# A change to a kernel

A Trainium2 kernel in raw Bass. Each change is traced through the code before it is run; then its result is given, and at the end why.

## The inputs

From the reference program:

~~~python
D_MODEL = 2048
BATCH = 1
SEQ = 512
DEPTH = 2
CHUNK = 64
Q_BLOCK = 128
PLE_DIM = 256
HEAD_DIM = 128
N_HEADS_FOX = D_MODEL // HEAD_DIM
EXPAND = 128
N_HEADS_HG = D_MODEL // EXPAND
HG_V_DIM = D_MODEL // N_HEADS_HG
EPS = 1e-6
NEG = -1e30
kernel_name = "fox_hgrn2_interleaved_sandwich_ple"
_drawn_inputs = setup_inputs
def setup_inputs(seed: int = 0) -> dict:
    key = jax.random.key(seed)
    ks = jax.random.split(key, 16)
    D, H = D_MODEL, N_HEADS_FOX
    n_fox = (DEPTH + 1) // 2
    n_hg = DEPTH // 2
    nrm = lambda k, shape, fan: jax.random.normal(k, shape, jnp.float32) * fan ** -0.5
    gain = lambda k, shape: 1.0 + 0.05 * jax.random.normal(k, shape, jnp.float32)
    return {
        "x": jax.random.normal(ks[0], (BATCH, SEQ, D), jnp.float32),
        "p": jax.random.normal(ks[1], (DEPTH, BATCH, SEQ, PLE_DIM), jnp.float32),
        "w_in_fox": nrm(ks[2], (n_fox, D, 4 * D + H), D),
        "b_f_fox": jax.random.uniform(ks[3], (n_fox, H), jnp.float32, 1.0, 4.0),
        "g_q_fox": gain(ks[4], (n_fox, HEAD_DIM)),
        "g_k_fox": gain(ks[5], (n_fox, HEAD_DIM)),
        "w_out_fox": nrm(ks[6], (n_fox, D, D), D),
        "w_in_hg": nrm(ks[7], (n_hg, D, 4 * D), D),
        "lb_logits": 0.1 * jax.random.normal(ks[8], (DEPTH, D), jnp.float32),
        "g_o_hg": gain(ks[9], (n_hg, HG_V_DIM)),
        "w_out_hg": nrm(ks[10], (n_hg, D, D), D),
        "pre_norm": gain(ks[11], (DEPTH, D)),
        "post_norm": gain(ks[12], (DEPTH, D)),
        "w_pe": nrm(ks[13], (DEPTH, PLE_DIM, D), PLE_DIM),
        "w_pg": nrm(ks[14], (DEPTH, D, D), D),
    }
def setup_inputs(seed=0):
    import zlib
    import numpy as np
    out = dict(_drawn_inputs(seed))
    spreads = {}
    factors = {'lb_logits': 8.0}
    for name, (base, spread) in spreads.items():
        noise = np.random.default_rng([zlib.crc32(name.encode()), seed]).standard_normal(out[name].shape)
        drawn = base * np.exp(spread * noise) if base else spread * noise
        out[name] = __import__('jax').numpy.asarray(drawn.astype(out[name].dtype))
    for name, factor in factors.items():
        out[name] = (out[name] * factor).astype(out[name].dtype)
    return out
~~~

## The kernel

This version passes the check below. Parts that the changes do not touch are left out, as marked.

~~~python
from contextlib import ExitStack
import concourse.bass as bass
from concourse import mybir
F32 = mybir.dt.float32
F32R = mybir.dt.float32r
U8 = mybir.dt.uint8
ALU = mybir.AluOpType
ACT = mybir.ActivationFunctionType
AX = mybir.AxisListType
P = 128
S = 512
D = 2048
KT = D // P
TB = S // P
H = D // P
PLE = 256
PK = PLE // P
EPS = 1e-6
NEG = -1e30
LEVELS = 7
UB = 8
UPT = KT // UB
PE_UNITS = PK * KT // UB
RAW, RING = 2, 4
NORM_LAG = 3
HI_AHEAD, LO_AHEAD = 3, 2
U_PE = 0
U_F = U_PE + 2 * PE_UNITS
U_FOX = U_F + UPT
U_OUT = [U_FOX + 4 * UPT * H, 0]
U_PG = [U_OUT[0] + UPT * KT, 0]
U_HG = U_PG[0] + UPT * KT
U_OUT[1] = U_HG + 4 * UPT * H
U_PG[1] = U_OUT[1] + UPT * KT
U_END = U_PG[1] + UPT * KT
T_PE = 0
T_F = T_PE + 2 * KT
T_FOX = T_F + 1
T_OUT = [T_FOX + 4 * H, 0]
T_PG = [T_OUT[0] + KT, 0]
T_HG = T_PG[0] + KT
T_OUT[1] = T_HG + 4 * H
T_PG[1] = T_OUT[1] + KT
N_HG = T_FOX + 4 * H
FOX_FILL = {0: [(0, 0, 8)], 1: [(1, 0, 4)], 3: [(1, 4, 8)], 4: [(2, 0, 7)], 5: [(3, 0, 2)], 6: [(3, 2, 5)],
            7: [(3, 5, 7)]}
HG_FILL = {0: [(0, 0, 3)], 1: [(0, 3, 6)], 2: [(0, 6, 8)], 3: [(1, 0, 3)], 4: [(1, 3, 6)], 5: [(1, 6, 8)],
           6: [(2, 0, 3)], 7: [(2, 3, 6)], 8: [(2, 6, 7), (3, 0, 1)], 9: [(3, 1, 4)], 10: [(3, 4, 6)], 12: [(3, 6, 7)]}
FOX_HI = {0: (0, 2, []), 1: (2, 8, [3]), 2: (8, 15, []), 3: (0, 0, [4]), 5: (0, 0, [5])}
FOX_LO = {0: (0, 2, []), 1: (2, 6, []), 2: (6, 9, []), 3: (9, 11, [2]), 4: (11, 15, [3]), 6: (0, 0, [4]),
          7: (0, 0, [5])}
HG_HI = {0: (0, 6, []), 1: (6, 10, [3]), 2: (10, 15, []), 3: (0, 0, [4]), 5: (0, 0, [5])}
HG_LO = {0: (0, 6, []), 1: (6, 8, [2]), 2: (8, 11, [3]), 3: (11, 15, []), 4: (0, 0, [4]), 5: (0, 0, [5])}
G_PRE, G_POST, G_LB, G_Q, G_K, G_O, G_ROWS = 0, 2 * KT, 4 * KT, 6 * KT, 6 * KT + 1, 6 * KT + 2, 6 * KT + 3
def trunk(nc, x, p, w_in_fox, b_f_fox, g_q_fox, g_k_fox, w_out_fox, w_in_hg, lb_logits, g_o_hg,
          w_out_hg, pre_norm, post_norm, w_pe, w_pg, c_ident, c_causal, c_levels, out):
    pe_scr = nc.dram_tensor("pe_scr", (2 * KT, P, S), F32, kind="Internal").ap()
    c_scr = nc.dram_tensor("c_scr", (H, S), F32, kind="Internal").ap()
    def rows_of(w):
        return w.rearrange("(k p) n -> p k n", p=P)
# ... lines 61 to 66 left out
    with ctx:
        def sb(name, shape, dt=F32):
            return ctx.enter_context(nc.sbuf_tensor(name, shape, dt))
        def sem(name):
            return ctx.enter_context(nc.semaphore(name))
        ctx.enter_context(nc.allow_non_contiguous_dma(reason="one column of forget biases"))
        hT = sb("hT", [P, KT, S])
        xhi = sb("xhi", [P, KT, S], F32R)
        xlo = sb("xlo", [P, KT, S], F32R)
        yT = sb("yT", [P, KT, S])
# ... lines 77 to 81 left out
        ones = sb("ones", [P, P])
        causal = sb("causal", [P, P])
        levels = sb("levels", [P, LEVELS, S // 2], U8)
        gcol = sb("gcol", [P, P])
# ... lines 86 to 91 left out
        def wk(i, n=1):
            return work[:, i * S:(i + n) * S]
# ... lines 94 to 99 left out
        sq2, acc = [wk(5), wk(6)], wk(13)
        tg2, pe2, hout2, ostage2 = [wk(0), wk(1)], [wk(2), wk(3)], [wk(7), wk(8)], [wk(9), wk(10)]
# ... lines 102 to 107 left out
        FR = slice(P - 32, P)
        bank = [ctx.enter_context(nc.psum_tensor(f"bank{i}", [P, S], F32)) for i in range(8)]
        w_loaded = [sem(f"w_loaded{i}") for i in range(RAW)]
        hi_done, lo_done, w_used = sem("hi_done"), sem("lo_done"), sem("w_used")
        embed_done, tile_out = sem("embed_done"), sem("tile_out")
        xhi_done, x_ready = sem("xhi_done"), sem("x_ready")
        acc_zero, sq_done, acc_step = sem("acc_zero"), sem("sq_done"), sem("acc_step")
        norm_done, norm_rms, norm_ready = sem("norm_done"), sem("norm_rms"), sem("norm_ready")
        y_ready, yo_ready, yn_ready, hn_ready = sem("y_ready"), sem("yo_ready"), sem("yn_ready"), sem("hn_ready")
        tg_ready, h_new = sem("tg_ready"), sem("h_new")
# ... lines 118 to 143 left out
        def wait(eng, s, value):
            if not (isinstance(value, int) and value <= 0):
                eng.wait_ge(s, value)
        def end_of(k):
            return 2 * UPT - 1 if isinstance(k, int) and k == 0 else UPT * k + UPT
        def loop(eng, first, last, body):
            with eng.Fori(first, last) as i:
                body(i)
# ... lines 152 to 154 left out
            def load(u, i, per, src, k=UB):
                n = u + per * i
                if not isinstance(n, int) or n >= RAW:
                    sp.wait_ge(lo_done, n - RAW + 1)
                dst = raw[:, u % RAW, :].rearrange("p (k n) -> p k n", k=k)
                sp.dma_start(dst, src).then_inc(w_loaded[u % RAW], 16)
            def tile_units(u, i, per, w, col):
                for j in range(UPT):
                    load(u + j, i, per, w[:, UB * j:UB * (j + 1), bass.ds(col, P)])
# ... lines 164 to 175 left out
            def fox_head(n):
                for j in range(4):
                    tile_units(U_FOX + UPT * j, n - 1, 4 * UPT, wf, n * P + (j * D - P))
            def hg_head(n):
                for j, part in enumerate((2, 1, 0, 3)):
                    tile_units(U_HG + UPT * j, n - 1, 4 * UPT, wh, n * P + (part * D - P))
            def square(u, w):
                def pair(i):
                    for j in range(2):
                        tile_units(u + UPT * j, i, 2 * UPT, w, (2 * i + j) * P)
                for m in range(2 * UPT):
                    half, j = m // 2, m % 2
                    load(u + m, 0, 0, w[:, UB * half:UB * (half + 1), j * P:(j + 1) * P])
                loop(sp, 2, KT // 2 + 1, lambda i: pair(i - 1))
# ... lines 190 to 196 left out
        def _(pool):
# ... lines 198 to 200 left out
            def load_x(k, slot):
                if not (isinstance(k, int) and k < 4):
                    pool.wait_ge(x_turned, k - 3)
                pool.dma_start(xstage[slot].rearrange("p (t n) -> p t n", t=TB),
                               x_tok[:, :, bass.ds(k * P, P)]).then_inc(x_in[slot], 16)
# ... lines 206 to 211 left out
            def embed_unit(i, j, loads=True):
                if loads:
                    for m in range(2):
                        load_x(4 * i + 2 * j + m + 4, 2 * j + m)
                for f in range(4):
                    pool.wait_ge(tile_out, 8 * i + 4 * j + f + 1)
                    pool.dma_start(pe_scr[8 * i + 4 * j + f], pe_tile[f]).then_inc(pe_stored[f], 16)
# ... lines 219 to 224 left out
            def decay_row(g):
                if not isinstance(g, int):
                    pool.wait_ge(negm_ready, TB * g)
                pool.dma_start(ckb, c_scr[bass.ds(g, 1), :].to_broadcast([P, S])).then_inc(ck_in, 16)
                pool.wait_ge(ck_in, 16 * g + 16)
                pool.tensor_tensor(ckm.rearrange("p (t n) -> p t n", t=TB),
                                   ckb.rearrange("p (t n) -> p t n", t=TB),
                                   causal[:, :].unsqueeze(1).to_broadcast([P, TB, P]),
                                   ALU.subtract).then_inc(ckm_ready, 1)
            pool.wait_ge(const_in, 32)
            pool.wait_ge(f_ln, 2)
            pool.wait_ge(cq_ready, 1)
            decay_row(0)
            loop(pool, 1, H, decay_row)
            for lay in range(2):
                def add_h(k, lay=lay):
                    pool.wait_ge(yn_ready, KT * lay + k + 1)
                    pool.tensor_tensor(hT[:, k], hT[:, k], yT[:, k], ALU.add).then_inc(hn_ready, 1)
                loop(pool, 0, KT, add_h)
                def load_pe(i, lay=lay):
                    for j in range(2):
                        if not isinstance(i, int):
                            pool.wait_ge(h_new, KT * lay + 2 * i + j - 1)
                        pool.dma_start(pe2[j], pe_scr[KT * lay + 2 * i + j]).then_inc(pe_in[j], 16)
                def store_out(i):
                    for j in range(2):
                        pool.wait_ge(out_staged, 2 * i + j + 1)
                        pool.dma_start(out_tok[:, :, bass.ds((2 * i + j) * P, P)],
                                       ostage2[j].rearrange("p (t n) -> p t n", t=TB)).then_inc(out_stored[j], 16)
# ... lines 254 to 260 left out
                    def turn(i):
                        load_pe(i)
                        store_out(i - 1)
# ... lines 264 to 268 left out
        def _(act):
            def split(u, i=0, per=0):
                n = u + per * i
                if isinstance(n, int) and n >= U_END:
                    return
                act.wait_ge(w_loaded[u % RAW], 16 * (u // RAW + 1) + (16 * per // RAW) * i)
                wait(act, w_used, n - RING + 1)
                act.activation(whi[:, u % RING].rearrange("p k n -> p (k n)"), raw[:, u % RAW, :],
                               ACT.Copy).then_inc(hi_done, 1)
            def split_x(src, scale_at=None, ready=None, base=0):
                def one(k):
                    if ready is not None:
                        act.wait_ge(ready, base + k + 1)
                    scale = 1.0 if scale_at is None else gcol[:, bass.ds(scale_at + k, 1)]
                    act.activation(xhi[:, k], src[:, k], ACT.Copy, scale=scale).then_inc(xhi_done, 1)
                loop(act, 0, KT, one)
            def split_y(lay, k):
                act.wait_ge(y_ready, KT * lay + k + 1)
                act.activation(xhi[:, k], yT[:, k], ACT.Copy).then_inc(xhi_done, 1)
            def token_rms(stage):
                act.wait_ge(norm_done, stage + 1)
                act.activation(rinv[:, :], bank[7][:, :], ACT.Sqrt, bias=eps_c, scale=1.0 / D).then_inc(norm_rms, 1)
            act.wait_ge(g_turned, 1)
            act.activation(gcol[:, 0:G_ROWS], bank[7][:, 0:G_ROWS], ACT.Copy).then_inc(g_ready, 1)
            for n in range(2 * PK):
                act.wait_ge(pt_p, n + 1)
                act.activation(xhi[:, KT - 2 * PK + n], bank[2 + n][:, :], ACT.Copy).then_inc(phi_done, 1)
            for u in range(HI_AHEAD):
                split(u)
            act.wait_ge(p_ready, 2 * PK)
            def take_x(k, slot):
                act.wait_ge(x_turned, k + 1)
                act.activation(hT[:, k], bank[2 + slot][:, :], ACT.Copy).then_inc(h_ready, 1)
                wait(act, acc_step, k - 1)
                act.activation(sq2[slot], bank[2 + slot][:, :], ACT.Square).then_inc(sq_done, 1)
            def split_h(k):
                act.wait_ge(h_ready, k + 1)
                act.activation(xhi[:, k], hT[:, k], ACT.Copy,
                               scale=gcol[:, G_PRE + k:G_PRE + k + 1]).then_inc(xhi_done, 1)
            act.wait_ge(lb_sem, 2)
            act.activation(lbc[:, 0:2], lbc[:, 0:2], ACT.Exp).then_inc(lb_exp, 1)
            for u in range(2 * PE_UNITS):
                split(U_PE + u + HI_AHEAD)
                for slot in range(2):
                    take_x(2 * u + slot, slot)
                split_h(u)
            for k in range(2 * PE_UNITS, KT):
                if k == KT - 2 * PK:
                    act.wait_ge(w_used, U_F)
                split_h(k)
            split(U_F + HI_AHEAD)
            token_rms(0)
            split(U_F + 1 + HI_AHEAD)
            act.wait_ge(f_pre, 1)
            act.activation(fa[FR, :], fl[FR, :], ACT.Abs).then_inc(f_exp, 1)
            act.wait_ge(f_exp, 1)
            act.activation(fa[FR, :], fa[FR, :], ACT.Exp, scale=-1.0).then_inc(f_exp, 1)
            act.wait_ge(f_exp, 2)
            act.activation(fa[FR, :], fa[FR, :], ACT.Ln, bias=one_c[FR, :]).then_inc(f_ln, 1)
            def fox_head(h, proj=True, attn=True, first=False, fill=None):
                g = h - 1
                for u in range(4 * UPT):
# ... lines 331 to 334 left out
                    if first and u == 4:
                        act.wait_ge(f_turned, 1)
                        act.activation(cq[:, :, :], bank[6][:, 0:TB * 32].rearrange("p (t n) -> p t n", t=TB),
                                       ACT.Copy).then_inc(cq_ready, 1)
                        for n in range(4):
                            act.wait_ge(pe_stored[n], 16 * (KT // 2))
# ... lines 341 to 368 left out
            def hg_head(h, proj=True, attn=True, first=False, fill=None):
                g = h - 1
                for u in range(4 * UPT):
# ... lines 372 to 392 left out
                    if attn and u == 6:
                        act.wait_ge(ostat_done, g + 1)
                        act.activation(osq, bank[7][:, :], ACT.Sqrt, bias=eps_c, scale=1.0 / P).then_inc(orms_ready, 1)
                    if proj and u == 7:
                        act.wait_ge(tile_out, N_HG + 4 * h + 3)
                        act.activation(tq_t, q_t, ACT.Tanh).then_inc(tq_ready, 1)
            for lay, head in enumerate((fox_head, hg_head)):
                head(0, attn=False, first=True)
                loop(act, 1, H, head)
                def fill(u, lay=lay):
                    first, last, units = (FOX_HI, HG_HI)[lay].get(u, (0, 0, []))
                    for k in range(first, last):
                        split_y(lay, k)
                    for m in units:
                        split(U_OUT[lay] + m)
                act.wait_ge(w_used, U_OUT[lay])
                head(H, proj=False, fill=fill)
                split_y(lay, KT - 1)
                split(U_OUT[lay] + 2 * UPT + 2)
                def out_pair(i, lay=lay):
                    for j in range(2):
                        if not isinstance(i, int):
                            for m in range(UPT):
                                split(U_OUT[lay] + UPT * j + m + HI_AHEAD, i, 2 * UPT)
                        k = 2 * i + j
                        act.wait_ge(yo_ready, KT * lay + k + 1)
                        if not isinstance(i, int):
                            act.wait_ge(acc_step, KT * (2 * lay + 1) + k - 1)
                        act.activation(sq2[j], yT[:, k], ACT.Square).then_inc(sq_done, 1)
                out_pair(0)
                loop(act, 1, KT // 2, out_pair)
                split(U_PG[lay] + HI_AHEAD)
                token_rms(2 * lay + 1)
                split_x(hT, ready=hn_ready, base=KT * lay)
                for m in range(HI_AHEAD + 1, HI_AHEAD + 2 * UPT):
                    split(U_PG[lay] + m)
                def gate_pair(i, lay=lay):
                    for j in range(2):
                        k = 2 * i + j
                        if not (isinstance(i, int) and i == 0):
                            for m in range(UPT):
                                split(U_PG[lay] + UPT * j + m + HI_AHEAD, i, 2 * UPT)
                        act.wait_ge(w_used, U_PG[lay] + end_of(k))
                        if not isinstance(i, int):
                            act.wait_ge(h_new, KT * lay + k - 1)
                        act.activation(tg2[j], bank[T_PG[lay] % 2 ^ j][:, :], ACT.Tanh, scale=0.5).then_inc(tg_ready, 1)
                        if lay == 0:
                            act.wait_ge(h_new, k + 1)
                            if not isinstance(i, int):
                                act.wait_ge(acc_step, 2 * KT + k - 1)
                            act.activation(sq2[j], hT[:, k], ACT.Square).then_inc(sq_done, 1)
                        elif not (isinstance(k, int) and k == 0):
                            stage_out(k - 1, 1 - j)
                def stage_out(k, slot):
                    act.wait_ge(outT_done, k + 1)
                    if not isinstance(k, int):
                        if slot == 0:
                            act.wait_ge(out_stored[0], 8 * k)
                        else:
                            act.wait_ge(out_stored[1], 8 * k - 8)
                    elif k >= 2:
                        act.wait_ge(out_stored[slot], 16 * (k // 2))
                    act.activation(ostage2[slot], bank[2 + slot][:, :], ACT.Copy).then_inc(out_staged, 1)
                gate_pair(0)
                if lay == 0:
                    loop(act, 1, KT // 2, gate_pair)
                    act.wait_ge(w_used, U_HG)
                    split_x(hT, scale_at=G_PRE + KT)
                else:
                    gate_pair(1)
                    loop(act, 2, KT // 2 - 1, gate_pair)
                    gate_pair(KT // 2 - 1)
                    stage_out(KT - 1, 1)
        @block.vector
        def _(dve):
            steps = {"fixed": 0, "turn": None}
            def link(ins):
                ins.then_inc(v_step, 1)
                steps["fixed"] += 1
                turn = steps["turn"]
                dve.wait_ge(v_step, steps["fixed"] if turn is None else steps["fixed"] + turn)
            def linked_loop(first, last, links, body):
                start = steps["fixed"]
                with dve.Fori(first, last) as i:
                    steps["turn"] = links * (i - first)
                    body(i)
                    steps["turn"] = None
                assert steps["fixed"] == start + links, steps["fixed"] - start
                steps["fixed"] = start + links * (last - first)
            def split(u, i=0, per=0):
                n = u + per * i
                if isinstance(n, int) and n >= U_END:
                    return
                dve.wait_ge(hi_done, n + 1)
                wait(dve, w_used, n - RING + 1)
                dve.tensor_tensor(wlo[:, u % RING].rearrange("p k n -> p (k n)"), raw[:, u % RAW, :],
                                  whi[:, u % RING].rearrange("p k n -> p (k n)").bitcast(F32),
                                  ALU.subtract).then_inc(lo_done, 1)
            def split_one(stage, src, k):
                dve.wait_ge(xhi_done, KT * stage + k + 1)
                dve.tensor_tensor(xlo[:, k], src[:, k], xhi[:, k].bitcast(F32), ALU.subtract).then_inc(x_ready, 1)
            def split_scaled(stage, scale_at):
                def one(k):
                    dve.wait_ge(xhi_done, KT * stage + k + 1)
                    dve.scalar_tensor_tensor(xlo[:, k], hT[:, k], gcol[:, bass.ds(scale_at + k, 1)],
                                             xhi[:, k].bitcast(F32), ALU.mult, ALU.subtract).then_inc(x_ready, 1)
                loop(dve, 0, KT, one)
            def zero_acc():
                link(dve.memset(acc, 0.0))
            def add_square(k, stage, slot):
                dve.wait_ge(sq_done, KT * stage + k + 1)
                wait(dve, acc_step, KT * stage + k)
                dve.tensor_tensor(acc, acc, sq2[slot], ALU.add).then_inc(acc_step, 1)
            def token_rinv(stage):
                dve.wait_ge(norm_rms, stage + 1)
                dve.reciprocal(rinv[:, :], rinv[:, :]).then_inc(norm_ready, 1)
                dve.wait_ge(norm_ready, stage + 1)
            def take_tile(t0, used, dst, halve=False):
                dve.wait_ge(w_used, used)
                src = bank[t0 % 2][:, :]
                if halve:
                    dve.scalar_tensor_tensor(dst, src, 0.5, rinv[:, :], ALU.mult, ALU.mult).then_inc(tile_out, 1)
                else:
                    dve.tensor_tensor(dst, src, rinv[:, :], ALU.mult).then_inc(tile_out, 1)
            dve.memset(small[:, 2:3], 0.0)
            dve.memset(ones[:, :], 1.0).then_inc(const_set, 1)
            dve.memset(eps_c, EPS)
            dve.memset(one_c, 1.0)
            dve.memset(acc, 0.0)
            link(dve.memset(small[:, 3:4], 0.0))
            for n in range(2 * PK):
                dve.wait_ge(phi_done, n + 1)
                dve.tensor_tensor(xlo[:, KT - 2 * PK + n], bank[2 + n][:, :],
                                  xhi[:, KT - 2 * PK + n].bitcast(F32), ALU.subtract).then_inc(p_ready, 1)
            for u in range(LO_AHEAD):
                split(u)
# ... lines 529 to 542 left out
            lower, upper = lbc[:, 4], lbc[:, 5]
            def split_h(k):
                dve.wait_ge(xhi_done, k + 1)
                dve.scalar_tensor_tensor(xlo[:, k], hT[:, k], gcol[:, G_PRE + k:G_PRE + k + 1],
                                         xhi[:, k].bitcast(F32), ALU.mult, ALU.subtract).then_inc(x_ready, 1)
            for u in range(2 * PE_UNITS):
                split(U_PE + u + LO_AHEAD)
                for f in range(4):
                    if f < 3:
                        dve.wait_ge(embed_done, 3 * u + f + 1)
                    else:
                        dve.wait_ge(w_used, u + 1)
                    wait(dve, pe_stored[f], 16 * u)
                    dve.tensor_copy(pe_tile[f], bank[embed_banks[f]][:, :]).then_inc(tile_out, 1)
                    if f == 1 and u:
                        add_square(2 * u - 1, 0, 1)
                    if f == 3:
                        add_square(2 * u, 0, 0)
                split_h(u)
            add_square(KT - 1, 0, 1)
            for k in range(2 * PE_UNITS, KT):
                split_h(k)
            split(U_F + LO_AHEAD)
            token_rinv(0)
            split(U_F + 1 + LO_AHEAD)
            dve.wait_ge(const_in, 32)
# ... lines 569 to 573 left out
            link(dve.memset(fone, 1.0))
            dve.wait_ge(w_used, U_F + UPT)
            dve.tensor_tensor(fl[FR, :], bank[T_F % 2][FR, :], rinv[FR, :], ALU.mult).then_inc(tile_out, 1)
            dve.wait_ge(tile_out, T_F + 1)
            dve.wait_ge(bias_in, 16)
            dve.tensor_scalar(fl[FR, :], fl[FR, :], bf_c[FR, :], None, ALU.add).then_inc(f_pre, 1)
            dve.wait_ge(f_ln, 1)
            dve.scalar_tensor_tensor(fl[FR, :], fl[FR, :], 0.0, fa[FR, :], ALU.min, ALU.subtract).then_inc(f_ln, 1)
            dve.wait_ge(f_ln, 2)
            dve.tensor_tensor_scan(fc[FR, :], fone[FR, :], fl[FR, :], 0.0, ALU.mult, ALU.add).then_inc(f_cum, 1)
            def fox_head(h, proj=True, attn=True, fill=None):
                g = h - 1
                for u in range(4 * UPT):
# ... lines 587 to 634 left out
            def score_of(t):
                return {0: bank[6][:, 384:512], 1: bank[7][:, 0:256], 2: bank[6][:, 0:384], 3: bank[5][:, :]}[t]
            def pairs(tile, n):
                return tile.rearrange("p (b e n) -> p b e n", e=2, n=n)
            def tree_of(lv):
                if lv == 0:
                    return f_t
                at = S - (S >> (lv - 1))
                return tree[:, at:at + (S >> lv)]
            def hg_head(h, proj=True, attn=True, first=False, fill=None):
# ... lines 645 to 661 left out
                for u in range(4 * UPT):
# ... lines 663 to 715 left out
                    if attn and u == 7:
                        dve.wait_ge(hg_tz, g + 1)
                        link(dve.scalar_tensor_tensor(tz_t, tz_t, 1.0, z_t, ALU.add, ALU.mult))
                        dve.tensor_tensor(yT[:, g], o_t, tz_t, ALU.mult).then_inc(y_ready, 1)
            for lay, (head, links) in enumerate(((fox_head, 4), (hg_head, 6))):
                if lay:
                    head(0, attn=False, first=True)
                else:
                    head(0, attn=False)
                linked_loop(1, H, links, head)
                def fill(u, lay=lay):
                    first, last, units = (FOX_LO, HG_LO)[lay].get(u, (0, 0, []))
                    for k in range(first, last):
                        split_one(3 * lay + 1, yT, k)
                    for m in units:
                        split(U_OUT[lay] + m)
                head(H, proj=False, fill=fill)
                split_one(3 * lay + 1, yT, KT - 1)
                zero_acc()
                def out_pair(i, lay=lay):
                    for j in range(2):
                        k = 2 * i + j
                        if not isinstance(i, int):
                            for m in range(UPT):
                                split(U_OUT[lay] + UPT * j + m + LO_AHEAD, i, 2 * UPT)
                        dve.wait_ge(w_used, U_OUT[lay] + end_of(k))
                        dve.tensor_copy(yT[:, k], bank[T_OUT[lay] % 2 ^ j][:, :]).then_inc(yo_ready, 1)
                        add_square(k, 2 * lay + 1, j)
                out_pair(0)
                loop(dve, 1, KT // 2, out_pair)
                for m in range(LO_AHEAD, 2 * UPT):
                    split(U_PG[lay] + m)
                token_rinv(2 * lay + 1)
                def scale_y(k, lay=lay):
                    dve.scalar_tensor_tensor(yT[:, k], yT[:, k], gcol[:, bass.ds(G_POST + KT * lay + k, 1)],
                                             rinv[:, :], ALU.mult, ALU.mult).then_inc(yn_ready, 1)
                def scale_and_split(k, lay=lay):
                    scale_y(k)
                    split_one(3 * lay + 2, hT, k - NORM_LAG)
                for k in range(NORM_LAG):
                    scale_y(k)
                loop(dve, NORM_LAG, KT, scale_and_split)
                for k in range(KT - NORM_LAG, KT):
                    split_one(3 * lay + 2, hT, k)
                for m in range(2 * UPT, LO_AHEAD + 2 * UPT):
                    split(U_PG[lay] + m)
                if lay == 0:
                    zero_acc()
                def gate_pair(i, lay=lay):
                    for j in range(2):
                        k = 2 * i + j
                        if not (isinstance(i, int) and i == 0):
                            for m in range(UPT):
                                split(U_PG[lay] + UPT * j + m + LO_AHEAD, i, 2 * UPT)
                        dve.wait_ge(tg_ready, KT * lay + k + 1)
                        dve.wait_ge(pe_in[j], 16 * (KT // 2) * lay + 16 * i + 16)
                        link(dve.scalar_tensor_tensor(tg2[j], tg2[j], 1.0, pe2[j], ALU.add, ALU.mult))
                        if lay and not isinstance(i, int):
                            dve.wait_ge(outT_done, k - 1)
                        dst = hout2[j] if lay else hT[:, k]
                        dve.scalar_tensor_tensor(dst, tg2[j], 0.5, hT[:, k], ALU.mult, ALU.add).then_inc(h_new, 1)
                        if lay == 0:
                            add_square(k, 2, j)
                gate_pair(0)
                if lay == 0:
                    linked_loop(1, KT // 2, 2, gate_pair)
                    split_scaled(3, G_PRE + KT)
                else:
                    linked_loop(1, KT // 2 - 1, 2, gate_pair)
                    dve.wait_ge(outT_done, KT - 2)
                    gate_pair(KT // 2 - 1)
        @block.tensor
        def _(pe):
            def product(dst, u, b, k, first, last):
                hi, lo = whi[:, u % RING, b], wlo[:, u % RING, b]
                pe.matmul(dst, hi, xhi[:, k], start=first, stop=False)
                pe.matmul(dst, hi, xlo[:, k], start=False, stop=False)
                return pe.matmul(dst, lo, xhi[:, k], start=False, stop=last)
            def unit(u, i, per, t0, t, half, freed=tile_out, stage=None, mid=None):
                pe.wait_ge(lo_done, u + per * i + 1)
                if half == 0:
                    wait(pe, freed, t - 1)
                for b in range(UB):
                    k = UB * half + b
                    if stage is not None:
                        pe.wait_ge(x_ready, KT * stage + k + 1)
                    ins = product(bank[t0 % 2][:, :], u, b, k, k == 0, k == KT - 1)
                    if b == UB // 2 - 1 and mid is not None:
                        mid()
                ins.then_inc(w_used, 1)
            def piece(u0, t0, stage, m, first, last):
                half, j = m // 2, m % 2
                if first == 0:
                    pe.wait_ge(lo_done, u0 + m + 1)
                for b in range(first, last):
                    k = UB * half + b
                    pe.wait_ge(x_ready, KT * stage + k + 1)
                    ins = product(bank[(t0 + j) % 2][:, :], u0 + m, b, k, k == 0, k == KT - 1)
                    if b == UB - 1:
                        ins.then_inc(w_used, 1)
            def turn(dst, src, n, ins=None):
                for t in range(n):
                    ins = pe.transpose(dst[:, t * P:(t + 1) * P], src[:, t * P:(t + 1) * P], ident[:, :])
                return ins
            def sum_squares(stage):
                pe.wait_ge(acc_step, KT * (stage + 1))
                pe.matmul(bank[7][:, :], ones[:, :], acc, start=True, stop=True).then_inc(norm_done, 1)
            pe.wait_ge(gvec_in, 112)
            pe.transpose(bank[7][:, 0:G_ROWS], grow[0:G_ROWS, :], ident[0:G_ROWS, 0:G_ROWS]).then_inc(g_turned, 1)
            for i in range(2):
                pe.wait_ge(p_in[i], 16)
                for k in range(PK):
                    for t in range(TB):
# ... lines 829 to 833 left out
            def turn_x(k):
                pe.wait_ge(x_in[k % 4], 16 * (k // 4) + 16)
                wait(pe, sq_done, k - 1)
                turn(bank[2 + k % 2], xstage[k % 4], TB).then_inc(x_turned, 1)
            for u in range(2 * PE_UNITS):
                i, j = u // PE_UNITS, u % PE_UNITS
                pe.wait_ge(lo_done, u + 1)
                for f in range(4):
                    wait(pe, tile_out, 4 * u + f - 3)
                    for k in range(PK):
                        at = KT - 2 * PK + PK * i + k
# ... lines 845 to 851 left out
            def turn_c():
                pe.wait_ge(f_cum, 1)
                for t in range(TB):
                    ins = pe.transpose(bank[6][:, 32 * t:32 * (t + 1)], fc[FR, t * P:(t + 1) * P], ident[FR, FR])
                ins.then_inc(f_turned, 1)
# ... lines 857 to 899 left out
            def hg_head(h, proj=True, attn=True, first=False, fill=None):
                g = h - 1
                def level(lv):
                    n = 1 << lv
                    pe.wait_ge(level_ready, (LEVELS + 1) * g + lv + 1)
                    if lv >= 2:
                        pe.wait_ge(att_ready, LEVELS * g + lv - 1)
                    for t in range(TB):
                        rhs = q_t[:, t * P:(t + 1) * P].rearrange("p (b e n) -> p b e n", e=2, n=n)[:, :, 1]
                        dst = bank[2 + lv % 2][:, t * P // 2:(t + 1) * P // 2].rearrange("p (b n) -> p b n", n=n)
                        ins = pe.matmul(dst, k_t[:, t * P:(t + 1) * P], rhs, start=True, stop=True)
                    ins.then_inc(level_done, 1)
                def slot(n):
# ... lines 913 to 942 left out
                    if n == 12:
                        pe.wait_ge(osq_ready, g + 1)
                        pe.matmul(bank[7][:, :], ones[:, :], osq, start=True, stop=True).then_inc(ostat_done, 1)
                for u in range(4 * UPT):
                    if attn:
# ... lines 948 to 959 left out
            for lay, head in enumerate((fox_head, hg_head)):
                head(0, attn=False, first=True)
                loop(pe, 1, H, head)
                def fill(n, lay=lay):
                    for m, b0, b1 in (FOX_FILL, HG_FILL)[lay].get(n, []):
                        if (m, b0) == (1, 0):
                            pe.wait_ge(tile_out, (T_FOX, N_HG)[lay] + 4 * H)
                        piece(U_OUT[lay], T_OUT[lay], 3 * lay + 1, m, b0, b1)
                head(H, proj=False, fill=fill)
                for m in (2, 3):
                    piece(U_OUT[lay], T_OUT[lay], 3 * lay + 1, m, UB - 1, UB)
                def out_pair(i, lay=lay):
                    for j in range(2):
                        for half in range(UPT):
                            unit(U_OUT[lay] + UPT * j + half, i, 2 * UPT, T_OUT[lay] + j,
                                 2 * i + j + KT * lay, half, freed=yo_ready)
                loop(pe, 1, KT // 2, out_pair)
                sum_squares(2 * lay + 1)
                for m in (0, 2):
                    for b in range(UB):
                        for j in range(2):
                            piece(U_PG[lay], T_PG[lay], 3 * lay + 2, m + j, b, b + 1)
                def gate_pair(i, lay=lay):
                    for j in range(2):
                        k = 2 * i + j
                        for half in range(UPT):
                            unit(U_PG[lay] + UPT * j + half, i, 2 * UPT, T_PG[lay] + j,
                                 k + KT * lay, half, freed=tg_ready)
                            if lay:
                                if isinstance(i, int) and j == 0:
                                    turn_out(half, half)
                                elif half == 0:
                                    turn_out(k - 1, 1 - j)
                def turn_out(k, slot):
                    pe.wait_ge(h_new, KT + k + 1)
                    wait(pe, out_staged, k - 1)
                    turn(bank[2 + slot], hout2[slot], TB).then_inc(outT_done, 1)
                if lay == 0:
# ... lines 998 to 1002 left out
_INS = ["x", "p", "w_in_fox", "b_f_fox", "g_q_fox", "g_k_fox", "w_out_fox", "w_in_hg", "lb_logits", "g_o_hg",
        "w_out_hg", "pre_norm", "post_norm", "w_pe", "w_pg"]
def kernel(**inputs):
# ... lines 1006 to 1020 left out
    for name in _INS + list(consts):
        a = consts[name] if name in consts else _np.ascontiguousarray(inputs[name])
        arrays[f"in_{name}_dram"] = a
        args.append(nc.dram_tensor(f"in_{name}_dram", a.shape, _mybir.dt.from_np(a.dtype), kind="ExternalInput").ap())
    args.append(nc.dram_tensor("out_0_dram", (1, S, D), _mybir.dt.float32, kind="ExternalOutput").ap())
# ... lines 1026 to 1029 left out
~~~

## The check

Each version is built for the chip and then run in the instruction-level simulator with its race detector on. The run must end, and the outputs must be finite and agree with the reference within bounds. A version can fail by a data race, a semaphore race, a deadlock, NaN or inf, wrong values, a read of memory that it has not written, or a refusal by the build. The simulator fills memory that was never written with NaN and refuses most reads of bytes that still belong to an earlier tile. The race detector takes semaphore waits and drains, with what follows from them, as order. Queue order serves between TensorE's matmuls and transposes, except in the row-tile case below; on another engine it does not order a compute instruction's write after an earlier compute instruction's read, whatever the distance. It also counts as data races, when nothing orders them, two engines on one PSUM bank and 32-partition quadrant, reads included; two matmuls from different row tiles of one tiling mode into one bank and quadrant; and two Pool instructions in which different Q7 cores both read or both write the same 16 partitions, the cores being counted from each operand's start partition. A wait on an engine's compute instruction covers its earlier compute instructions. Most reads of SBUF or PSUM bytes last written under another tensor's name are refused, padding included.

## Change 1, to the kernel above

~~~diff
--- before.py
+++ after.py
@@ -23,6 +23,7 @@
 PE_UNITS = PK * KT // UB
 RAW, RING = 2, 4
 NORM_LAG = 3
+GATE_BANKS = [4, 5]
 HI_AHEAD, LO_AHEAD = 3, 2
 U_PE = 0
 U_F = U_PE + 2 * PE_UNITS
@@ -47,10 +48,9 @@
 HG_FILL = {0: [(0, 0, 3)], 1: [(0, 3, 6)], 2: [(0, 6, 8)], 3: [(1, 0, 3)], 4: [(1, 3, 6)], 5: [(1, 6, 8)],
            6: [(2, 0, 3)], 7: [(2, 3, 6)], 8: [(2, 6, 7), (3, 0, 1)], 9: [(3, 1, 4)], 10: [(3, 4, 6)], 12: [(3, 6, 7)]}
 FOX_HI = {0: (0, 2, []), 1: (2, 8, [3]), 2: (8, 15, []), 3: (0, 0, [4]), 5: (0, 0, [5])}
-FOX_LO = {0: (0, 2, []), 1: (2, 6, []), 2: (6, 9, []), 3: (9, 11, [2]), 4: (11, 15, [3]), 6: (0, 0, [4]),
-          7: (0, 0, [5])}
+FOX_LO = {3: [2], 4: [3], 6: [4], 7: [5]}
 HG_HI = {0: (0, 6, []), 1: (6, 10, [3]), 2: (10, 15, []), 3: (0, 0, [4]), 5: (0, 0, [5])}
-HG_LO = {0: (0, 6, []), 1: (6, 8, [2]), 2: (8, 11, [3]), 3: (11, 15, []), 4: (0, 0, [4]), 5: (0, 0, [5])}
+HG_LO = {1: [2], 2: [3], 4: [4], 5: [5]}
 G_PRE, G_POST, G_LB, G_Q, G_K, G_O, G_ROWS = 0, 2 * KT, 4 * KT, 6 * KT, 6 * KT + 1, 6 * KT + 2, 6 * KT + 3
 def trunk(nc, x, p, w_in_fox, b_f_fox, g_q_fox, g_k_fox, w_out_fox, w_in_hg, lb_logits, g_o_hg,
           w_out_hg, pre_norm, post_norm, w_pe, w_pg, c_ident, c_causal, c_levels, out):
@@ -237,6 +237,11 @@
             decay_row(0)
             loop(pool, 1, H, decay_row)
             for lay in range(2):
+                def split_y(k, lay=lay):
+                    pool.wait_ge(xhi_done, KT * (3 * lay + 1) + k + 1)
+                    pool.tensor_tensor(xlo[:, k], yT[:, k], xhi[:, k].bitcast(F32),
+                                       ALU.subtract).then_inc(x_ready, 1)
+                loop(pool, 0, KT - 1, split_y)
                 def add_h(k, lay=lay):
                     pool.wait_ge(yn_ready, KT * lay + k + 1)
                     pool.tensor_tensor(hT[:, k], hT[:, k], yT[:, k], ALU.add).then_inc(hn_ready, 1)
@@ -275,13 +280,16 @@
                 wait(act, w_used, n - RING + 1)
                 act.activation(whi[:, u % RING].rearrange("p k n -> p (k n)"), raw[:, u % RAW, :],
                                ACT.Copy).then_inc(hi_done, 1)
-            def split_x(src, scale_at=None, ready=None, base=0):
+            def split_h(lay, first, last, scaled=False):
                 def one(k):
-                    if ready is not None:
-                        act.wait_ge(ready, base + k + 1)
-                    scale = 1.0 if scale_at is None else gcol[:, bass.ds(scale_at + k, 1)]
-                    act.activation(xhi[:, k], src[:, k], ACT.Copy, scale=scale).then_inc(xhi_done, 1)
-                loop(act, 0, KT, one)
+                    if not scaled:
+                        act.wait_ge(hn_ready, KT * lay + k + 1)
+                    scale = gcol[:, bass.ds(G_PRE + KT + k, 1)] if scaled else 1.0
+                    act.activation(xhi[:, k], hT[:, k], ACT.Copy, scale=scale).then_inc(xhi_done, 1)
+                if last - first == 1:
+                    one(first)
+                else:
+                    loop(act, first, last, one)
             def split_y(lay, k):
                 act.wait_ge(y_ready, KT * lay + k + 1)
                 act.activation(xhi[:, k], yT[:, k], ACT.Copy).then_inc(xhi_done, 1)
@@ -301,7 +309,7 @@
                 act.activation(hT[:, k], bank[2 + slot][:, :], ACT.Copy).then_inc(h_ready, 1)
                 wait(act, acc_step, k - 1)
                 act.activation(sq2[slot], bank[2 + slot][:, :], ACT.Square).then_inc(sq_done, 1)
-            def split_h(k):
+            def split_x(k):
                 act.wait_ge(h_ready, k + 1)
                 act.activation(xhi[:, k], hT[:, k], ACT.Copy,
                                scale=gcol[:, G_PRE + k:G_PRE + k + 1]).then_inc(xhi_done, 1)
@@ -311,11 +319,11 @@
                 split(U_PE + u + HI_AHEAD)
                 for slot in range(2):
                     take_x(2 * u + slot, slot)
-                split_h(u)
+                split_x(u)
             for k in range(2 * PE_UNITS, KT):
                 if k == KT - 2 * PK:
                     act.wait_ge(w_used, U_F)
-                split_h(k)
+                split_x(k)
             split(U_F + HI_AHEAD)
             token_rms(0)
             split(U_F + 1 + HI_AHEAD)
@@ -411,35 +419,40 @@
                 split(U_OUT[lay] + 2 * UPT + 2)
                 def out_pair(i, lay=lay):
                     for j in range(2):
-                        if not isinstance(i, int):
+                        if not (isinstance(i, int) and i == 0):
                             for m in range(UPT):
                                 split(U_OUT[lay] + UPT * j + m + HI_AHEAD, i, 2 * UPT)
                         k = 2 * i + j
                         act.wait_ge(yo_ready, KT * lay + k + 1)
-                        if not isinstance(i, int):
-                            act.wait_ge(acc_step, KT * (2 * lay + 1) + k - 1)
+                        if not (isinstance(i, int) and i == 0):
+                            act.wait_ge(acc_step, (KT - 1) * (2 * lay + 1) + k - 1)
                         act.activation(sq2[j], yT[:, k], ACT.Square).then_inc(sq_done, 1)
                 out_pair(0)
                 loop(act, 1, KT // 2, out_pair)
                 split(U_PG[lay] + HI_AHEAD)
                 token_rms(2 * lay + 1)
-                split_x(hT, ready=hn_ready, base=KT * lay)
-                for m in range(HI_AHEAD + 1, HI_AHEAD + 2 * UPT):
-                    split(U_PG[lay] + m)
-                def gate_pair(i, lay=lay):
+                split_h(lay, 0, KT - 2)
+                for m in (1, 2):
+                    split(U_PG[lay] + HI_AHEAD + m)
+                    split_h(lay, KT - 3 + m, KT - 2 + m)
+                split(U_PG[lay] + HI_AHEAD + 3)
+                def gate_pair(i, lay=lay, last=False):
                     for j in range(2):
                         k = 2 * i + j
                         if not (isinstance(i, int) and i == 0):
                             for m in range(UPT):
                                 split(U_PG[lay] + UPT * j + m + HI_AHEAD, i, 2 * UPT)
                         act.wait_ge(w_used, U_PG[lay] + end_of(k))
-                        if not isinstance(i, int):
+                        if not (isinstance(i, int) and i == 0):
                             act.wait_ge(h_new, KT * lay + k - 1)
-                        act.activation(tg2[j], bank[T_PG[lay] % 2 ^ j][:, :], ACT.Tanh, scale=0.5).then_inc(tg_ready, 1)
+                        src = bank[GATE_BANKS[j] if isinstance(i, int) and i == 0 else T_PG[lay] % 2 ^ j]
+                        act.activation(tg2[j], src[:, :], ACT.Tanh, scale=0.5).then_inc(tg_ready, 1)
+                        if last and j == 1:
+                            split_h(lay, 0, 3, scaled=True)
                         if lay == 0:
                             act.wait_ge(h_new, k + 1)
-                            if not isinstance(i, int):
-                                act.wait_ge(acc_step, 2 * KT + k - 1)
+                            if not (isinstance(i, int) and i == 0):
+                                act.wait_ge(acc_step, 2 * (KT - 1) + k - 1)
                             act.activation(sq2[j], hT[:, k], ACT.Square).then_inc(sq_done, 1)
                         elif not (isinstance(k, int) and k == 0):
                             stage_out(k - 1, 1 - j)
@@ -455,9 +468,9 @@
                     act.activation(ostage2[slot], bank[2 + slot][:, :], ACT.Copy).then_inc(out_staged, 1)
                 gate_pair(0)
                 if lay == 0:
-                    loop(act, 1, KT // 2, gate_pair)
-                    act.wait_ge(w_used, U_HG)
-                    split_x(hT, scale_at=G_PRE + KT)
+                    loop(act, 1, KT // 2 - 1, gate_pair)
+                    gate_pair(KT // 2 - 1, last=True)
+                    split_h(lay, 3, KT, scaled=True)
                 else:
                     gate_pair(1)
                     loop(act, 2, KT // 2 - 1, gate_pair)
@@ -491,17 +504,19 @@
             def split_one(stage, src, k):
                 dve.wait_ge(xhi_done, KT * stage + k + 1)
                 dve.tensor_tensor(xlo[:, k], src[:, k], xhi[:, k].bitcast(F32), ALU.subtract).then_inc(x_ready, 1)
-            def split_scaled(stage, scale_at):
+            def split_scaled(stage, scale_at, first, last):
                 def one(k):
                     dve.wait_ge(xhi_done, KT * stage + k + 1)
                     dve.scalar_tensor_tensor(xlo[:, k], hT[:, k], gcol[:, bass.ds(scale_at + k, 1)],
                                              xhi[:, k].bitcast(F32), ALU.mult, ALU.subtract).then_inc(x_ready, 1)
-                loop(dve, 0, KT, one)
+                loop(dve, first, last, one)
             def zero_acc():
                 link(dve.memset(acc, 0.0))
             def add_square(k, stage, slot):
+                if isinstance(k, int) and k == KT - 1:
+                    return
                 dve.wait_ge(sq_done, KT * stage + k + 1)
-                wait(dve, acc_step, KT * stage + k)
+                wait(dve, acc_step, (KT - 1) * stage + k)
                 dve.tensor_tensor(acc, acc, sq2[slot], ALU.add).then_inc(acc_step, 1)
             def token_rinv(stage):
                 dve.wait_ge(norm_rms, stage + 1)
@@ -559,7 +574,6 @@
                     if f == 3:
                         add_square(2 * u, 0, 0)
                 split_h(u)
-            add_square(KT - 1, 0, 1)
             for k in range(2 * PE_UNITS, KT):
                 split_h(k)
             split(U_F + LO_AHEAD)
@@ -724,25 +738,24 @@
                     head(0, attn=False)
                 linked_loop(1, H, links, head)
                 def fill(u, lay=lay):
-                    first, last, units = (FOX_LO, HG_LO)[lay].get(u, (0, 0, []))
-                    for k in range(first, last):
-                        split_one(3 * lay + 1, yT, k)
-                    for m in units:
+                    for m in (FOX_LO, HG_LO)[lay].get(u, []):
                         split(U_OUT[lay] + m)
                 head(H, proj=False, fill=fill)
+                dve.wait_ge(x_ready, KT * (3 * lay + 1) + KT - 1)
                 split_one(3 * lay + 1, yT, KT - 1)
                 zero_acc()
                 def out_pair(i, lay=lay):
                     for j in range(2):
                         k = 2 * i + j
-                        if not isinstance(i, int):
+                        if not (isinstance(i, int) and i == 0):
                             for m in range(UPT):
                                 split(U_OUT[lay] + UPT * j + m + LO_AHEAD, i, 2 * UPT)
                         dve.wait_ge(w_used, U_OUT[lay] + end_of(k))
                         dve.tensor_copy(yT[:, k], bank[T_OUT[lay] % 2 ^ j][:, :]).then_inc(yo_ready, 1)
                         add_square(k, 2 * lay + 1, j)
                 out_pair(0)
-                loop(dve, 1, KT // 2, out_pair)
+                loop(dve, 1, KT // 2 - 1, out_pair)
+                out_pair(KT // 2 - 1)
                 for m in range(LO_AHEAD, 2 * UPT):
                     split(U_PG[lay] + m)
                 token_rinv(2 * lay + 1)
@@ -757,11 +770,11 @@
                 loop(dve, NORM_LAG, KT, scale_and_split)
                 for k in range(KT - NORM_LAG, KT):
                     split_one(3 * lay + 2, hT, k)
-                for m in range(2 * UPT, LO_AHEAD + 2 * UPT):
-                    split(U_PG[lay] + m)
+                    if k >= KT - 2:
+                        split(U_PG[lay] + 2 * UPT + k - KT + 2)
                 if lay == 0:
                     zero_acc()
-                def gate_pair(i, lay=lay):
+                def gate_pair(i, lay=lay, last=False):
                     for j in range(2):
                         k = 2 * i + j
                         if not (isinstance(i, int) and i == 0):
@@ -774,12 +787,15 @@
                             dve.wait_ge(outT_done, k - 1)
                         dst = hout2[j] if lay else hT[:, k]
                         dve.scalar_tensor_tensor(dst, tg2[j], 0.5, hT[:, k], ALU.mult, ALU.add).then_inc(h_new, 1)
+                        if last and j == 1:
+                            split_scaled(3, G_PRE + KT, 0, 3)
                         if lay == 0:
                             add_square(k, 2, j)
                 gate_pair(0)
                 if lay == 0:
-                    linked_loop(1, KT // 2, 2, gate_pair)
-                    split_scaled(3, G_PRE + KT)
+                    linked_loop(1, KT // 2 - 1, 2, gate_pair)
+                    gate_pair(KT // 2 - 1, last=True)
+                    split_scaled(3, G_PRE + KT, 3, KT)
                 else:
                     linked_loop(1, KT // 2 - 1, 2, gate_pair)
                     dve.wait_ge(outT_done, KT - 2)
@@ -803,14 +819,14 @@
                     if b == UB // 2 - 1 and mid is not None:
                         mid()
                 ins.then_inc(w_used, 1)
-            def piece(u0, t0, stage, m, first, last):
+            def piece(u0, banks, stage, m, first, last):
                 half, j = m // 2, m % 2
                 if first == 0:
                     pe.wait_ge(lo_done, u0 + m + 1)
                 for b in range(first, last):
                     k = UB * half + b
                     pe.wait_ge(x_ready, KT * stage + k + 1)
-                    ins = product(bank[(t0 + j) % 2][:, :], u0 + m, b, k, k == 0, k == KT - 1)
+                    ins = product(bank[banks[j]][:, :], u0 + m, b, k, k == 0, k == KT - 1)
                     if b == UB - 1:
                         ins.then_inc(w_used, 1)
             def turn(dst, src, n, ins=None):
@@ -818,8 +834,10 @@
                     ins = pe.transpose(dst[:, t * P:(t + 1) * P], src[:, t * P:(t + 1) * P], ident[:, :])
                 return ins
             def sum_squares(stage):
-                pe.wait_ge(acc_step, KT * (stage + 1))
-                pe.matmul(bank[7][:, :], ones[:, :], acc, start=True, stop=True).then_inc(norm_done, 1)
+                pe.wait_ge(acc_step, (KT - 1) * (stage + 1))
+                pe.matmul(bank[7][:, :], ones[:, :], acc, start=True, stop=False)
+                pe.wait_ge(sq_done, KT * (stage + 1))
+                pe.matmul(bank[7][:, :], ones[:, :], sq2[1], start=False, stop=True).then_inc(norm_done, 1)
             pe.wait_ge(gvec_in, 112)
             pe.transpose(bank[7][:, 0:G_ROWS], grow[0:G_ROWS, :], ident[0:G_ROWS, 0:G_ROWS]).then_inc(g_turned, 1)
             for i in range(2):
@@ -964,10 +982,10 @@
                     for m, b0, b1 in (FOX_FILL, HG_FILL)[lay].get(n, []):
                         if (m, b0) == (1, 0):
                             pe.wait_ge(tile_out, (T_FOX, N_HG)[lay] + 4 * H)
-                        piece(U_OUT[lay], T_OUT[lay], 3 * lay + 1, m, b0, b1)
+                        piece(U_OUT[lay], [T_OUT[lay] % 2, T_OUT[lay] % 2 ^ 1], 3 * lay + 1, m, b0, b1)
                 head(H, proj=False, fill=fill)
                 for m in (2, 3):
-                    piece(U_OUT[lay], T_OUT[lay], 3 * lay + 1, m, UB - 1, UB)
+                    piece(U_OUT[lay], [T_OUT[lay] % 2, T_OUT[lay] % 2 ^ 1], 3 * lay + 1, m, UB - 1, UB)
                 def out_pair(i, lay=lay):
                     for j in range(2):
                         for half in range(UPT):
@@ -978,7 +996,7 @@
                 for m in (0, 2):
                     for b in range(UB):
                         for j in range(2):
-                            piece(U_PG[lay], T_PG[lay], 3 * lay + 2, m + j, b, b + 1)
+                            piece(U_PG[lay], GATE_BANKS, 3 * lay + 2, m + j, b, b + 1)
                 def gate_pair(i, lay=lay):
                     for j in range(2):
                         k = 2 * i + j
~~~

### Trace

1. Hunks in order.
 - `GATE_BANKS = [4, 5]`; `FOX_LO`/`HG_LO` keep only weight units.
 - Pool gains `split_y`: xhi and yT in, `xlo` out, `x_ready` up, k = 0..14.
 - ACT: `split_x` becomes `split_h(lay, first, last, scaled)`; the old `split_h(k)` becomes `split_x(k)`. `acc_step` thresholds move to 15 per stage, the `U_PG` splits are interleaved, the first gate pair reads banks 4 and 5, and the `w_used, U_HG` wait goes.
 - DVE: `split_scaled` takes a range, `add_square` skips int k = 15, `x_ready` is waited for before k = 15, last pairs are peeled, and lo splits are interleaved.
 - PE: `piece` takes banks; `sum_squares` uses two matmuls, the second on `sq2[1]`.

2. Pool `split_y`, lay 0. It waits `xhi_done >= 16*1+k+1`, so 17 for k=0, 24 for k=7, 31 for k=14. May it overwrite `xlo` while projections read it? ACT increments only after `act.wait_ge(w_used, U_OUT[lay])`, so every head projection has finished. yT comes through `y_ready`, which ACT waited on. In lay 1 the waits are 65 to 79, behind the same `U_OUT[1]` wait. Operands are SBUF fp32-sized, all starting at partition 0, so each Q7 core uses its own partitions. Legal and ordered.

3. Can the two producers of `x_ready` mix? DVE's stage 0 gives 16, and DVE issues it before any yT. Pool starts behind `y_ready`, so it adds 17..31. DVE waits `x_ready, 16+15` = 31 before its k=15, making 32. Stages 2 and 3 are DVE alone: 48, 64. Lay 1 Pool: 65..79, DVE 80. No wait can be met by a different increment.

4. Does Pool block itself? Before `split_y` come the decay rows, the last needing `negm_ready` 60, which heads supply. PE fill pieces need k up to 14 from ACT's fill and Pool, neither of which waits on those pieces. The first pieces of units 0 and 1 keep their `lo_done` sources, and the unit lists [2],[3],[4],[5] sit at the same u as before in both tables. No cycle is visible.

5. Later writers. DVE `tensor_copy(yT[:, k])` follows its wait for 31, covering all Pool reads. ACT's stage 2 `xhi` writes wait for `hn_ready`, incremented by Pool after its `split_y` loop. DVE's stage 2 `xlo` writes follow those. The new reads of xhi and yT are protected.

6. `acc_step` counts. Stage 0: u=0 adds k=0; u=1..7 adds 2u-1 and 2u, ending at 14, so 15 steps. Stage 1 add k waits `15+k`: 15, 22, 29, and ends at 30. Is k=15 ever symbolic on DVE? The loops run i=1..6, then i=7 is a Python int, so the skip is taken. Stage 2 gate does likewise, ending at 45; stage 3 ends at 60. ACT's reuse wait for k=2, stage 1, is 15+1=16, exactly the add of k=0 from the same slot. For k=15 it is 29, the add of 13. In stage 2 k=2 waits 31, also correct. Arithmetic agrees everywhere.

7. `sum_squares`. PE waits 15*(stage+1) and then `sq_done` 16*(stage+1). `sq2[1]` then holds k=15 since 15 is odd. The first matmul has start=True, the second start=False on the same bank 7, nothing between them, so per the Trainium skill's PSUM page the second adds onto set bits. Who overwrites `sq2[1]` or the yT[15] that ACT squares? Stage 1 successors, `scale_y` and gate squares, follow `norm_done` through `norm_rms`. In stage 0 the head work needs `rinv`. For stage 2, many of the lines of `hg_head` and the PE tail are left out. Bank 1's reader, `tensor_copy` of k=15, is covered because ACT's square waited `yo_ready`.

8. Interleaved weight splits at `U_PG`, call it G. ACT order: G+3, rms, xhi 0..13, G+4, xhi 14, G+5, xhi 15, G+6. DVE: G+2, G+3, rinv, xlo 0..14, G+4, xlo 15, G+5. Does it lock?
 - ACT G+4 waits `w_used` G+1: unit 0 is half 0, needing `x_ready` through k=7. Supplied.
 - ACT G+5 waits G+2, also half 0; its load waits `lo_done` G+4, reached by DVE's G+3.
 - ACT G+6 waits `w_used` G+3, needing xlo 15, whose xhi was already issued; its load needs `lo_done` G+5, from DVE's G+4, which precedes xlo 15.
 - DVE G+4 needs `hi_done` G+5, issued before xhi 14; DVE G+5 needs G+6, issued before xhi 15.
 All units 4, 5, 6 and 4, 5 remain; the loop continues at G+7 and G+6. It advances.

9. Gate banks. Are 4 and 5 still read by anyone when PE writes them? PE has waited DVE's and ACT's stage 1 counts, both after the head. ACT k=0 waits `end_of(0)` = 3, the unit closing bank 4; k=1 waits 4, bank 5. ACT selects `GATE_BANKS[j]` only at int i=0. Unit k=2 goes to bank `T_PG%2`, waiting `tg_ready` 1. Later head use of banks 4/5 follows `tg_ready` 2. `turn_out` uses 2 and 3. Output pieces keep `[T%2, T%2^1]`, identical to `(t0+j)%2`. No bank is shared.

10. Removed `w_used, U_HG` wait. The scaled split of 0..2 follows the tanh of k=15, which waits `U_PG[0] + 2*15+2` = G+32 = `U_HG`. Same value. hT 0..2 are final, as `h_new >= 14` was waited. DVE's k=15 update needs `tg_ready`, already given, then waits `xhi_done` 49..51, which ACT issues before waiting `h_new` 16. No cycle. The remaining 3..15 follow that wait, so hT 14 and 15 are final. DVE's peeled pair keeps fixed link counting: the loop of six turns restores `fixed`, and two further links follow.

11. Forecast. The riskiest access is Pool's `xlo` write beside PE's reads, closed by `act.wait_ge(w_used, U_OUT[lay])` through `xhi_done`. The longer life of `sq2[1]` is closed by `norm_done` as far as printed lines go; only left-out stage 2 lines remain uncertain. A pass is expected.

Verdict before the run: it passes the check (chance of passing: 85 in 100).

### Result

The version passed the check.

## Why change 1 passed

A near version deadlocked:

~~~text
DeadlockException: Deadlock detected!
simulate(): machine quiescent with 5 timeline(s) still parked — deadlock:
  Core 0: SP waits for DVE, DVE waits for ACT, ACT waits for SP.
  The program has branches, so an instruction said to be still to come may never run.
  Core 0: SP is stuck at I-210 (DMACopy, kernel.py:160): lo_done (Sem103) is 168 and must be >= 169. DVE I-2364 (TensorTensor, kernel.py:501) would add 1, but comes 4 instructions after I-2358, where DVE is stuck; 45 more instructions would add to it.
[cut]
~~~

From that version to this one:

~~~diff
--- before.py
+++ after.py
@@ -420,10 +420,10 @@
                 def out_pair(i, lay=lay):
                     for j in range(2):
-                        if not isinstance(i, int):
+                        if not (isinstance(i, int) and i == 0):
                             for m in range(UPT):
                                 split(U_OUT[lay] + UPT * j + m + HI_AHEAD, i, 2 * UPT)
                         k = 2 * i + j
                         act.wait_ge(yo_ready, KT * lay + k + 1)
-                        if not isinstance(i, int):
+                        if not (isinstance(i, int) and i == 0):
                             act.wait_ge(acc_step, (KT - 1) * (2 * lay + 1) + k - 1)
                         act.activation(sq2[j], yT[:, k], ACT.Square).then_inc(sq_done, 1)
@@ -444,5 +444,5 @@
                                 split(U_PG[lay] + UPT * j + m + HI_AHEAD, i, 2 * UPT)
                         act.wait_ge(w_used, U_PG[lay] + end_of(k))
-                        if not isinstance(i, int):
+                        if not (isinstance(i, int) and i == 0):
                             act.wait_ge(h_new, KT * lay + k - 1)
                         src = bank[GATE_BANKS[j] if isinstance(i, int) and i == 0 else T_PG[lay] % 2 ^ j]
@@ -452,5 +452,5 @@
                         if lay == 0:
                             act.wait_ge(h_new, k + 1)
-                            if not isinstance(i, int):
+                            if not (isinstance(i, int) and i == 0):
                                 act.wait_ge(acc_step, 2 * (KT - 1) + k - 1)
                             act.activation(sq2[j], hT[:, k], ACT.Square).then_inc(sq_done, 1)
@@ -748,5 +748,5 @@
                     for j in range(2):
                         k = 2 * i + j
-                        if not isinstance(i, int):
+                        if not (isinstance(i, int) and i == 0):
                             for m in range(UPT):
                                 split(U_OUT[lay] + UPT * j + m + LO_AHEAD, i, 2 * UPT)
~~~

The easiest place to break is the peeled DVE call `out_pair(KT // 2 - 1)`, whose `i` is a Python int. The new guard `if not (isinstance(i, int) and i == 0):` keeps its weight splits. With `U_OUT[0]` = 138, turn i=6 ends at unit 138+3+2+24 = 167, so `lo_done` is 168. Turn i=7 must split units 168 to 171.

The near version tested `not isinstance(i, int)` there and skipped all four. Its message shows `lo_done` at 168 with SP needing 169, which is `n - RAW + 1` for the load of unit 170. ACT's pair loop is still symbolic and splits units 169 and 170 before squaring k=14, so ACT waits for SP. DVE likely waits in `add_square` for that square; the message gives the cycle but not the wait's line. The deciding rule comes from the code: a guard on the type of `i` changes meaning when a turn is peeled.

The same guard edit in the peeled gate pair keeps ACT's `h_new` and `acc_step` waits before it reuses `tg2` and `sq2`. A version lacking only those was not run. Elsewhere, `hi_done` and `x_ready` order the interleaved splits, and `w_used` reaching 202 before the scaled splits equals the removed `U_HG` wait.

On a chip. No chip run of this version is shown, and a pass in the simulator leaves that open.

The trace in hindsight. The forecast was right. Steps 8 and 10 carried it by checking the interleaved splits and the removed wait. The trace missed the riskiest spot: step 6 noticed that i=7 is an int but tested only the skipped square, and step 8 began DVE at G+2 without asking who splits G and G+1. The peeled `out_pair` does.

Step 7 is false in "Bank 1's reader, `tensor_copy` of k=15": `T_OUT` is 97 and 193, both odd, so j=1 uses bank 0. The ordering it claims still holds.

Step 4 is false in saying that ACT's fill does not wait on the fill pieces. `split(U_OUT[lay] + 4)` and `split(U_OUT[lay] + 5)` wait for `w_used` to reach `U_OUT[lay] + 1` and `U_OUT[lay] + 2`, which the pieces of units 0 and 1 raise. No cycle follows, because `FOX_HI` and `HG_HI` place the splits of k = 0..14 at u = 0..2 and unit 4 only at u = 3.

Step 7's survival of `sq2[1]` in stage 2 and step 4's freedom from cycles in the heads rested partly on left-out lines; the passing run settles both for the checker only.

To carry over. When a loop's last turn is peeled into a call with a Python int, evaluate every `isinstance(i, int)` guard in the body for that turn, and recount the units split and the waits kept against the engines whose loops still run that turn symbolically.
